# A change to a kernel

A Trainium2 kernel in raw Bass. Each change is traced through the code before it is run; then its result is given, and at the end why.

## The inputs

From the reference program:

~~~python
D_MODEL = 1024
BATCH = 1
SEQ = 256
DEPTH = 1
N_HEADS = 8
HEAD_DIM = 64
ATTN_WIDTH = N_HEADS * HEAD_DIM
ATTN_SCALE = HEAD_DIM ** -0.5
IDX_HEADS = 8
IDX_DIM = 64
IDX_SCALE = (IDX_HEADS ** -0.5) * (IDX_DIM ** -0.5)
TOPK_MAX = 256
Q_BLOCK = 128
CONV_CH = 512
CONV_WIDTH = 31
N_BRANCH = 2
N_BUCKETS = 32
MAX_DISTANCE = 128
N_EXPERTS = 32
TOP_K_EXPERTS = 4
D_EXPERT = 1024
SWIGLU_LIMIT = 7.0
SWIGLU_ALPHA = 1.702
PLE_DIM = 256
LN_EPS = 1e-5
DEEPNORM_ALPHA = (2 * DEPTH) ** 0.25
DEEPNORM_BETA = (8 * DEPTH) ** -0.25
IN_SPLITS = [ATTN_WIDTH, ATTN_WIDTH, ATTN_WIDTH, IDX_HEADS * IDX_DIM, IDX_DIM, IDX_HEADS,
             2 * CONV_CH, D_MODEL, D_MODEL]
IN_COLS = sum(IN_SPLITS)
kernel_name = "hybrid_dsa_conformer_moe_block"
_drawn_inputs = setup_inputs
def setup_inputs(seed: int = 0) -> dict:
    key = jax.random.key(seed)
    ks = jax.random.split(key, 26)
    f32 = jnp.float32
    def nrm(k, shape, fan_in, scale=1.0):
        return jax.random.normal(k, shape, f32) * (scale * fan_in ** -0.5)
    def small(k, shape, s=0.02):
        return jax.random.normal(k, shape, f32) * s
    L = DEPTH
    return {
        "x": jax.random.normal(ks[0], (BATCH, SEQ, D_MODEL), f32),
        "p": jax.random.normal(ks[1], (DEPTH, BATCH, SEQ, PLE_DIM), f32),
        "w_in": nrm(ks[2], (L, D_MODEL, IN_COLS), D_MODEL),
        "b_in": small(ks[3], (L, IN_COLS)),
        "w_o_attn": nrm(ks[4], (L, ATTN_WIDTH, D_MODEL), ATTN_WIDTH),
        "w_dw": nrm(ks[5], (L, CONV_WIDTH, CONV_CH), CONV_WIDTH),
        "b_dw": small(ks[6], (L, CONV_CH)),
        "conv_ln_g": 1.0 + small(ks[7], (L, CONV_CH)),
        "conv_ln_b": small(ks[8], (L, CONV_CH)),
        "w_o_conv": nrm(ks[9], (L, CONV_CH, D_MODEL), CONV_CH),
        "w_out": nrm(ks[10], (L, D_MODEL, D_MODEL), D_MODEL, DEEPNORM_BETA),
        "ln1_g": 1.0 + small(ks[11], (L, D_MODEL)),
        "ln1_b": small(ks[12], (L, D_MODEL)),
        "w_router": nrm(ks[13], (L, D_MODEL, N_EXPERTS), D_MODEL),
        "b_router": small(ks[14], (L, N_EXPERTS), 0.01),
        "w_gate_up": nrm(ks[15], (L, N_EXPERTS, D_MODEL, 2 * D_EXPERT), D_MODEL),
        "b_gate_up": small(ks[16], (L, N_EXPERTS, 2 * D_EXPERT)),
        "w_down": nrm(ks[17], (L, N_EXPERTS, D_EXPERT, D_MODEL), D_EXPERT, DEEPNORM_BETA),
        "b_down": small(ks[18], (L, N_EXPERTS, D_MODEL)),
        "w_ple_gate": nrm(ks[19], (L, D_MODEL, D_MODEL), D_MODEL),
        "w_ple_proj": nrm(ks[20], (L, PLE_DIM, D_MODEL), PLE_DIM, DEEPNORM_BETA),
        "ln2_g": 1.0 + small(ks[21], (L, D_MODEL)),
        "ln2_b": small(ks[22], (L, D_MODEL)),
        "rel_bias": small(ks[23], (N_BUCKETS, N_HEADS), 0.5),
    }
def setup_inputs(seed=0):
    import zlib
    import numpy as np
    out = dict(_drawn_inputs(seed))
    spreads = {}
    factors = {'b_dw': 3.281,
     'conv_ln_g': 4.217,
     'conv_ln_b': 4.547,
     'b_router': 3.382,
     'b_gate_up': 8.0,
     'b_down': 6.627,
     'ln2_g': 2.748,
     'ln2_b': 2.828}
    for name, (base, spread) in spreads.items():
        noise = np.random.default_rng([zlib.crc32(name.encode()), seed]).standard_normal(out[name].shape)
        drawn = base * np.exp(spread * noise) if base else spread * noise
        out[name] = __import__('jax').numpy.asarray(drawn.astype(out[name].dtype))
    for name, factor in factors.items():
        out[name] = (out[name] * factor).astype(out[name].dtype)
    return out
~~~

## The kernel

This version passes the check below. Parts that the changes do not touch are left out, as marked.

~~~python
import concourse.bass as bass
from concourse import mybir
from contextlib import ExitStack
import math
import numpy as np
D, S, P = 1024, 256, 128
NT = S // P
KD = D // P
H, HD = 8, 64
TOPK = min(256, S // 4)
IDX_SCALE = (8 ** -0.5) * (64 ** -0.5)
CW, CC = 31, 512
# ... lines 13 to 15 left out
NE, TOPE = 32, 4
PD = 256
CAP = 64
# ... lines 19 to 23 left out
BELOW = -3.0e38
TAKEN = -3.4e38
NOT_THERE = 3.4e38
# ... lines 27 to 32 stand in the diff
ES = 11
SLOT = 2048
PAIR = 2 * SLOT
FRONT = ([("in", QI0, 256), ("in", QI0 + 256, 256), ("in", KI0, 72)]
# ... lines 37 to 59 left out
def program(nc, x, xT, pT, w_in, bT, bki, b_in, w_oa, w_oc, w_out, dwT, convT, ln1T, ln1g, ln1b, w_r, b_r,
# ... lines 61 to 64 left out
    with ctx:
        def sb(name, shape, dt=F32):
            return ctx.enter_context(nc.sbuf_tensor(name, shape, dt))
        def sem(name):
            return ctx.enter_context(nc.semaphore(name))
        ring = sb("ring", [P, NS, SLOT])
        arena = sb("arena", [P, 31575])
        bank = [ctx.enter_context(nc.psum_tensor(f"bank{i}", [P, 512], F32)) for i in range(8)]
# ... lines 73 to 76 left out
        SC = 2048
# ... lines 78 to 88 left out
        resT = view(SC + 2048, 2048).rearrange("p (k t) -> p k t", k=KD)
# ... lines 90 to 98 left out
        act_b = h_gate
# ... lines 100 to 126 left out
        ident, upper, ones = view(o, P), view(o + 2 * P, P), view(o + 3 * P, P)
        o += 512
        pT_sb = view(o + 1879, 512).rearrange("p (k t) -> p k t", k=2)
        iota_e = view(o, NE)
# ... lines 131 to 152 left out
        need = view(o + 1716, 1)[0:MORE, :]
        pass_c = view(o + 1717, 2)[0:MORE, :]
        above, expert_no = pass_c[:, 0:1], pass_c[:, 1:2]
        place = view(o + 1719, LIST)[0:MORE, :]
# ... lines 157 to 167 left out
        more = sb("more", [1, LIST + 1], I32)
        wide = sb("wide", [1, NE], I32)
        total = [[bank[2 * t + n] for n in range(2)] for t in range(NT)]
        gate_sum, up_sum, gate_turned, up_turned = bank[4], bank[5], bank[6], bank[7]
# ... lines 172 to 178 stand in the diff
        relb_in, relb_copied = sem("relb_in"), sem("relb_copied")
        tab_out, bias_in, ln_in = sem("tab_out"), sem("bias_in"), sem("ln_in")
        bias_masked = sem("bias_masked")
# ... lines 182 to 206 left out
        mask_ready, cum_done, more_ready = sem("mask_ready"), sem("cum_done"), sem("more_ready")
        rank_done, list_done = sem("rank_done"), sem("list_done")
        wide_ready = sem("wide_ready")
# ... lines 210 to 218 left out
        t_done, t_read = sem("t_done"), sem("t_read")
        sw_step = sem("sw_step")
        sig_in, sig_out, act_ready = sem("sig_in"), sem("sig_out"), sem("act_ready")
        d_done = sem("d_done")
        rows_out = sem("rows_out")
# ... lines 224 to 231 left out
        def w_view(i):
            what, _, n = FRONT[i]
# ... lines 234 to 238 left out
        def front_used(i):
# ... lines 240 to 244 left out
            if what == "in":
                return tile_done, 2 * sum(w == "in" and b != KI0 and not V0 <= b < QI0 for w, b, _ in FRONT[:i + 1])
# ... lines 247 to 252 left out
        NMP = NG + 2
        slots, turn_of, slot_no, last_in, filled = list(range(ES)), [0] * ES, [], [], []
# ... lines 255 to 261 stand in the diff
                slots.append(i)
        def slot_of(n):
            i = slot_no[n]
            if i >= NS // 2:
                return extra[i - NS // 2]
            i = 2 * (((NF + 1) // 2 + i) % (NS // 2))
            return ring[:, i:i + 2, :].rearrange("p a d -> p (a d)")
        def load_no(e, c):
            return e * CPE + c + (1 if e >= PP_E else 0)
        def pair_source(e, c):
            if c < 4:
# ... lines 273 to 285 stand in the diff
        pple = slot_of(PP)[:, 2 * D:4 * D].rearrange("p (t d) -> p t d", t=NT)
        h_sb = slot_of(NG - 1)[:, 0:2 * D].rearrange("p (t d) -> p t d", t=NT)
        hT = slot_of(NG - 1)[:, 2 * D:4 * D].rearrange("p (k t) -> p k t", k=KD)
        x1_rows = x1.rearrange("p t (c m r) -> p t c r m", c=4, r=2)
        h_rows = h_sb.rearrange("p t (c m r) -> p t c r m", c=2, r=4)
        def pg_view(k, j):
            return slot_of(NG + k // 4)[:, (k % 4) * D + j * 256:(k % 4) * D + (j + 1) * 256]
# ... lines 293 to 295 left out
            return bank[(6, 7, 2, 3)[j]][:, 0:256]
        def turn_bank(t, j):
# ... lines 298 to 305 stand in the diff
                    mm = pe.matmul(bank[b + k // 4][:, (k % 4) * P:(k % 4 + 1) * P], x1_rows[:, t, k // 2, k % 2, :],
                                   sel[:, t, :, :], start=(t == 0), stop=(t == NT - 1))
                if k % 4 == 3:
                    mm.then_inc(gath_done, 1)
        def turn_gates(pe, of):
            for t in range(NT):
                mm = pe.transpose(up_turned[:, t * P:(t + 1) * P], of[:, t].rearrange("p h c -> p (h c)"), ident)
            return mm
        def product(pe, to, rows, w, first, last):
            for half in range(2):
                mm = pe.matmul(to[half * CAP:(half + 1) * CAP, :], rows, w[:, half * 512:(half + 1) * 512],
# ... lines 317 to 323 left out
        def down_rows(a, i, r):
            at = r * P + i * CAP
            return a[:, at:at + CAP]
        def combine(pe, q, first=False, last=False, done=None):
# ... lines 328 to 335 left out
        def bias_of(e, g, f, n):
            at = g * 8 + f
# ... lines 338 to 340 left out
        def swiglu(v, e, b, of_gate, of_up, to, two, n=None):
            r = (e if n is None else n) * 2 + b
            skip = 0 if two else 1
            if b:
                v.wait_ge(act_ready, r * 2)
# ... lines 346 to 350 left out
            for j in range(2):
                at = slice(256 * j, 256 * j + 256)
                i = nc.vector.tensor_tensor(by_bias(up[:, at], 4), by_bias(of_up[:, at], 4), bias_of(e, 1, 4 * j, 4), ALU.add)
                if j:
                    i.then_inc(t_read, 1 + skip)
                    v.wait_ge(t_read, r + 1)
# ... lines 357 to 359 left out
                else:
                    i.then_inc(selb_ready, 3)
                    v.wait_ge(selb_ready, (e if n is None else n) * 3 + 3)
# ... lines 363 to 370 left out
                nc.vector.tensor_tensor(to[:, at], up[:, at], sg[:, at], ALU.mult).then_inc(act_ready, 1 + 2 * skip * j)
# ... lines 372 to 375 left out
        def one_hot(v, first):
            nc.vector.tensor_tensor(sel[:, :, :, :],
                                    iota_c[:, 0:CAP].unsqueeze(1).unsqueeze(1).to_broadcast([P, NT, 2, CAP]),
                                    slot1[:, :, bass.ds(first, 2)].unsqueeze(3).to_broadcast([P, NT, 2, CAP]),
                                    ALU.is_equal).then_inc(sel_ready, 1)
        def gates_by_slot(v, first, n0):
            v.wait_ge(sel_ready, n0)
            for q in range(2):
                for t in range(NT):
                    nc.vector.tensor_tensor(
                        selg[:, q, t, :, :], sel[:, t, q:q + 1, :].to_broadcast([P, 2, CAP]),
                        gate[:, t, bass.ds(first + q, 1)].unsqueeze(2).to_broadcast([P, 2, CAP]),
                        ALU.mult).then_inc(selg_ready if (q, t) == (1, 1) else selg_part, 1)
# ... lines 389 to 391 left out
        def select_second(v, e, q):
            v.wait_ge(sgt_done, 3 * e + 1)
            nc.vector.tensor_tensor(sel_b, iota_c[:, CAP:WIDE].unsqueeze(1).to_broadcast([P, NT, CAP]),
                                    slot1[:, :, bass.ds(e, 1)].to_broadcast([P, NT, CAP]),
                                    ALU.is_equal).then_inc(selb_ready, 1)
# ... lines 397 to 399 left out
            for t in range(NT):
                nc.vector.tensor_tensor(
                    selg[:, q, t, :, :], sel_b[:, t, :].unsqueeze(1).to_broadcast([P, 2, CAP]),
                    gate[:, t, bass.ds(e, 1)].unsqueeze(2).to_broadcast([P, 2, CAP]),
                    ALU.mult).then_inc(selg_part if t == 0 else selb_ready, 1)
# ... lines 405 to 409 left out
        def read_flag(eng, flag, e):
            if e == 1:
                eng.wait_ge(more_out, 1)
            eng.reg_load(flag, wide[0:1, e:e + 1] if e < NE else more[0:1, LIST:LIST + 1])
        with nc.Block() as block:
            @block.sync
            def _(sp):
                what, c0, n = FRONT[0]
                for quarter in range(4):
                    ks = slice(2 * quarter, 2 * quarter + 2)
# ... lines 420 to 424 left out
                for i, (what, c0, n) in enumerate(FRONT):
                    if i == 0:
                        continue
                    if i >= NS:
                        sp.wait_ge(*front_used(i - NS))
# ... lines 430 to 433 left out
                def into_ring(n):
                    for i in (NF + 2 * n - NS + 1, NF + 2 * n - NS + 2):
                        sp.wait_ge(*front_used(i if i < NF else i - NS))
                    early(n)
                into_ring(0)
                sp.wait_ge(lg_out, 8)
                early(9)
                sp.wait_ge(pv_done, 8)
                early(6)
                into_ring(1)
                sp.wait_ge(y_out, 8)
                early(7)
                into_ring(2)
                sp.wait_ge(y_done, 16)
                sp.wait_ge(merged_ready, 8)
# ... lines 449 to 452 left out
                early(10)
                sp.wait_ge(zeroed, 2)
# ... lines 455 to 461 stand in the diff
                        load_pair(sp, n, *divmod(n - (1 if n > PP else 0), CPE))
                for m in range(2):
                    n = NG + m
                    sp.wait_ge(*pair_read(last_in[n]))
                    sp.dma_start(slot_of(n), w_pg[m * 512:(m + 1) * 512, :].rearrange("(p r) d -> p (r d)", r=4)
                                 ).then_inc(e_in[slot_no[n]], 16)
                sp.wait_ge(*pair_read(NG - 2))
                sp.dma_start(lng2, ln2g.partition_broadcast(P)).then_inc(ln_in, 16)
                sp.dma_start(lnb2, ln2b.partition_broadcast(P)).then_inc(ln_in, 16)
                sp.wait_ge(more_out, 1)
                n_more = sp.value_load(more[0:1, LIST:LIST + 1], min_val=0, max_val=LIST)
# ... lines 473 to 479 stand in the diff
                    t, at = n // 2, slice((n % 2) * 512, (n % 2 + 1) * 512)
                    sp.wait_ge(out_ready, n + 1)
                    sp.dma_start(out[t * P:(t + 1) * P, at], pge[:, t, at]).then_inc(out_done, 16)
                sp.wait_ge(out_done, 16 * 2 * NT)
            @block.gpsimd
            def _(g):
                n = Tally()
                g.memset(ident, 0.0).then_inc(pool_chain, 1)
                g.memset(upper, 1.0).then_inc(pool_chain, 1)
                g.memset(u_sb[:, :, 0:CW - 1], 0.0).then_inc(consts, 1)
                g.memset(ones, 1.0).then_inc(consts, 1)
# ... lines 491 to 522 left out
            def _(pe):
# ... lines 524 to 615 left out
                def times_values(g):
                    pe.wait_ge(pt_out, g + 2)
                    for lo, t, first, last in ((0, 0, True, True), (P, 0, True, False), (S, 1, False, True)):
                        for h in (g, g + 1):
                            a, to = (h % 2) * 64, slice(min(lo, P), min(lo, P) + P)
# ... lines 621 to 626 left out
                pe.matmul(bank[7][:, 0:2 * NE], ones, route_sum[:, :], start=True, stop=True).then_inc(sums_done, 1)
                pe.wait_ge(probs_ready, 2)
                for g in range(0, H, 2):
# ... lines 630 to 635 left out
                    if g == 4:
                        pe.wait_ge(conv_y, 1)
                        pe.matmul(bank[7][:, 0:S], ones, ch_sum, start=True, stop=True).then_inc(mean_done, 1)
                pe.wait_ge(sq_ready, 1)
                pe.wait_ge(mean_out, 1)
                pe.matmul(bank[7][:, 0:S], ones, ch_sum, start=True, stop=True).then_inc(var_done, 1)
# ... lines 642 to 692 left out
                route(0, range(KD))
                turn_res(1, 1)
                mix(1, 3, range(4))
# ... lines 696 to 704 stand in the diff
                pe.matmul(bank[6][:, NE:2 * NE], ones, mask[:, 0, 0:NE], start=False, stop=True).then_inc(cum_done, 1)
                for t in range(NT):
                    pe.matmul(bank[4][0:1, 0:NE], ones[:, 0:1], mask[:, t, 0:NE], start=(t == 0), stop=(t == NT - 1))
                for j in range(NMORE):
                    for t in range(NT):
# ... lines 710 to 725 stand in the diff
                def use_gate_up(e, q, weights, wait_xt=False):
                    def part(k, g, w):
                        return product(pe, (gate_sum, up_sum)[g], XT[:, k, q, :], w[:, g * 1024:(g + 1) * 1024],
                                       k == 0, k == KD - 1)
                    for k in range(KD - 2):
                        if k % 2 == 0:
                            w = weights(k // 2)
                        if wait_xt and k % 4 == 0:
                            pe.wait_ge((xt_half, xt_ready)[k // 4], 1)
# ... lines 735 to 740 stand in the diff
                    for g in range(2):
                        part(KD - 2, g, w[:, 0:SLOT])
                        part(KD - 1, g, w[:, SLOT:PAIR]).then_inc(gu_done, 1)
                def use_gate_up_twice(e, q, weights):
                    for k in range(KD):
                        if k % 2 == 0:
                            pair_w = weights(k // 2)
                        w = pair_w[:, k % 2 * SLOT:(k % 2 + 1) * SLOT]
                        for g, to in enumerate((gate_turned, up_turned)):
                            product(pe, to, XT_b[:, k, :], w[:, g * 1024:(g + 1) * 1024], k == 0, k == KD - 1)
                        for g, to in enumerate((gate_sum, up_sum)):
# ... lines 752 to 757 stand in the diff
                    pe.wait_ge(t_read, e * 2 + 2)
                    for i in range(2):
                        w = weights(4 + i)
                        for r in range(4):
                            if i == 0 and r % 2 == 0:
                                pe.wait_ge(act_ready, e * 4 + (1 + r // 2))
                            mm = product(pe, gate_turned, down_rows(act, i, r), w[:, r * 1024:(r + 1) * 1024],
# ... lines 765 to 783 stand in the diff
                def next_gather(e):
                    pe.wait_ge(sel_ready, e // 2 + 2)
                    gather(pe)
                def before(e):
                    if e == 0:
                        pe.wait_ge(bias_rows, 32)
                        pe.wait_ge(bias_ready, 1)
                        combine(pe, 1, first=True)
                    else:
                        rows_of(e - 1, 1 - e % 2)
# ... lines 794 to 798 left out
                def embed(e):
# ... lines 800 to 803 left out
                    for j, to in enumerate((gate_sum, up_sum)):
                        for k in range(2):
                            mm = pe.matmul(to[:, :], pT_sb[:, k, t * P:(t + 1) * P], wpp[:, k, j * 512:(j + 1) * 512],
# ... lines 807 to 811 left out
                def one_round(e):
                    q = e % 2
                    weights = lambda c: pair(load_no(e, c))
# ... lines 815 to 820 stand in the diff
                            pe.wait_ge(g2_out, 3 * e + 3)
                        elif e:
                            pe.wait_ge(rows_out, 2 * e)
                        else:
                            pe.wait_ge(more_out, 1)
                        turn(pe, rows, to).then_inc(t_done, 1 + 2 * j)
                    read_flag(pe, flag, e + 1)
                    if e == 0:
                        turn_bias(gate_sum)
                    before(e)
# ... lines 831 to 835 left out
                def two_rounds(e):
                    q = e % 2
                    weights = lambda c: pair(load_no(e, c))
# ... lines 839 to 844 stand in the diff
                    pe.wait_ge(selb_ready, 3 * e + 1)
                    for k in range(KD):
# ... lines 847 to 851 left out
                    if e:
                        pe.wait_ge(rows_out, 2 * e)
                    else:
# ... lines 855 to 864 stand in the diff
                    pe.wait_ge(t_read, 2 * e + 1)
                    pe.wait_ge(selb_ready, 3 * e + 3)
                    for t in range(NT):
                        mm = pe.transpose(gate_sum[:, t * P:(t + 1) * P],
                                          selg[:, q, t].rearrange("p h c -> p (h c)"), ident)
# ... lines 870 to 872 left out
                        next_gather(e)
                    use_down_twice(e, weights)
# ... lines 875 to 884 stand in the diff
                            pe.wait_ge(xt_ready, e // 2 + 1)
                        pe.wait_ge(selg_ready, e // 2 + 1)
                    pe.br_ne(flag, 0, f"pe_two_rounds{e}", f"pe_one_round{e}")
# ... lines 888 to 891 left out
                pe.br_ne(flag, 0, "pe_more", "pe_no_more")
# ... lines 893 to 920 left out
                with pe.Fori(0, n_more) as r:
                    e = r + NE
                    def weights(c):
                        n = NMP + c
                        pe.wait_ge(e_in[slot_no[n]], r * 16 + filled[n])
# ... lines 926 to 932 left out
                    for j, (rows, to) in enumerate(((h_gate, gate_turned), (h_up, up_turned))):
# ... lines 934 to 936 left out
                        turn(pe, rows, to).then_inc(t_done, 1 + 2 * j)
# ... lines 938 to 946 left out
            def _(a):
# ... lines 948 to 981 left out
                for half in range(2):
                    a.activation(kiT[half * 64:half * 64 + 64, :], bank[6][0:64, 0:S], ACT.Identity,
                                 bias=bki_sb[half * 64:half * 64 + 64, :]).then_inc(ki_out, 1)
# ... lines 985 to 1049 left out
                flag = a.alloc_register("act_two_rounds")
                def gates_out(e, q, of, to, skip):
                    a.wait_ge(sgt_done, e * 3 + to)
# ... lines 1053 to 1057 left out
                def rows_from(of, to):
                    a.activation(ysb, of[:, :], ACT.Identity).then_inc(rows_out, to)
# ... lines 1060 to 1065 left out
                def embedded(e):
                    if e in (PP_E, PP_E + 2):
                        t = (e - PP_E) // 2
                        for j, of in enumerate((gate_sum, up_sum)):
                            a.wait_ge(pple_done, 2 * t + j + 1)
                            a.activation(pple[:, t, j * 512:(j + 1) * 512], of[:, :], ACT.Identity).then_inc(pple_out, 1)
                def one_round(e):
                    gates_out(e, e % 2, up_turned, 3, 2)
                    sums_out(e)
                    if e == 0:
                        bias_out(gate_sum)
                    read_flag(a, flag, e + 1)
# ... lines 1078 to 1084 stand in the diff
                    gates_out(e, q, up_turned, 1, 0)
                    if e == 0:
                        bias_out(gate_turned)
# ... lines 1088 to 1090 left out
                    for j, (rows, of) in enumerate(((h_gate, gate_sum), (h_up, up_sum))):
                        a.wait_ge(gu_done, 2 * e + 1 + j)
                        a.activation(rows, of[:, :], ACT.Identity).then_inc(h_out, 1)
                    read_flag(a, flag, e + 1)
                    for j, (rows, of) in enumerate(((h_gate, gate_turned), (h_up, up_turned))):
                        a.wait_ge(t_done, 4 * e + 1 + j)
                        a.activation(rows, of[:, :], ACT.Identity).then_inc(h_out, 1)
                    sigmoid(a, e, 0, True)
# ... lines 1099 to 1108 stand in the diff
                a.br("act_experts")
                for e in range(NE):
                    nc.switch_bb(f"act_two_rounds{e}", parent=top)
# ... lines 1112 to 1114 left out
                n_more = a.value_load(more[0:1, LIST:LIST + 1], min_val=0, max_val=LIST)
                with a.Fori(0, n_more) as r:
                    e = r + NE
                    xt_out(a, r + (NE // 2 + 1))
# ... lines 1119 to 1125 stand in the diff
                for e in range(NE):
                    a.br_ne(flag, 0, f"act_two_rounds{e}", f"act_one_round{e}")
                    nc.switch_bb(f"act_one_round{e}", parent=top)
# ... lines 1129 to 1131 left out
                a.br_ne(flag, 0, "act_more", "act_last")
# ... lines 1133 to 1144 left out
            def _(v):
# ... lines 1146 to 1150 left out
                nc.vector.tensor_scalar(bq, bT_sb[:, 4:8], 0.125, None, ALU.mult).then_inc(bq_ready, 1)
# ... lines 1152 to 1155 left out
                nc.vector.tensor_scalar(wsc, wsc, IDX_SCALE, None, ALU.mult).then_inc(wi_out, 1)
# ... lines 1157 to 1181 left out
                nc.vector.tensor_scalar(amask, rest, -3.2e38, NEG, ALU.is_gt, ALU.mult).then_inc(chosen, 1)
# ... lines 1183 to 1207 left out
                for t, (lo, n) in enumerate(((0, P), (P, S))):
                    nc.vector.tensor_reduce(mx[:, t, :], logit[:, :, lo:lo + n], AX.X, ALU.max).then_inc(v_chain, 1)
                    v.wait_ge(v_chain, c.up())
                    nc.vector.tensor_scalar(mx[:, t, :], mx[:, t, :], -1.0, None, ALU.mult).then_inc(max_ready, 1)
                v.wait_ge(consts, 10)
                for half in range(2):
                    at = slice(2 * half, 2 * half + 2)
                    v.wait_ge(tile_out, 16 + 4 * half)
                    nc.vector.tensor_tensor(u_sb[:, at, CW - 1:U], cy[:, at, :], cg[:, at, :], ALU.mult).then_inc(v_chain, 1)
                    v.wait_ge(v_chain, c.up())
                    for a in (2 * half, 2 * half + 1):
                        nc.vector.tensor_scalar(cy[:, a, :], u_sb[:, a, 0:S], dw[:, a, 0:1], cv[:, 0, a:a + 1],
                                                ALU.mult, ALU.add).then_inc(v_chain, 1)
                    c.up(2)
                    base = c.n
                    with v.Fori(0, (CW - 1) // TAPS) as i:
                        for k in range(TAPS):
                            j = i * TAPS + (k + 1)
                            for a in (2 * half, 2 * half + 1):
                                v.wait_ge(v_chain, i * (2 * TAPS) + (base - 1 + a % 2 + 2 * k))
                                nc.vector.scalar_tensor_tensor(cy[:, a, :], u_sb[:, a, bass.ds(j, S)],
                                                               dw[:, a, bass.ds(j, 1)], cy[:, a, :],
                                                               ALU.mult, ALU.add).then_inc(v_chain, 1)
# ... lines 1231 to 1244 left out
                nc.vector.tensor_scalar(route_sum[:, 0:NE], bank[7][:, 0:NE], -1.0, None, ALU.mult).then_inc(v_chain, 1)
# ... lines 1246 to 1249 left out
                nc.vector.tensor_scalar(mean, bank[7][:, 0:S], 1.0 / CC, None, ALU.mult).then_inc(mean_out, 1)
# ... lines 1251 to 1254 left out
                nc.vector.tensor_tensor(cg[:, :, :], cy[:, :, :], cy[:, :, :], ALU.mult).then_inc(v_chain, 1)
                v.wait_ge(v_chain, c.up())
                sum_channels(cg, sq_ready)
                def merge(n):
                    v.wait_ge(y_done, n + 1)
                    b = bank[n % 4][:, 0:S]
                    if n < 8:
                        nc.vector.tensor_tensor(merged[:, n, :], b, sga[:, n, :], ALU.mult).then_inc(y_out, 1)
                    else:
                        m = n - 8
                        nc.vector.tensor_tensor(sgc[:, m, :], b, sgc[:, m, :], ALU.mult).then_inc(y_out, 1)
# ... lines 1266 to 1271 left out
                nc.vector.tensor_tensor(cy[:, :, :], cy[:, :, :], std.unsqueeze(1).to_broadcast([P, 4, S]),
                                        ALU.mult).then_inc(v_chain, 1)
                v.wait_ge(v_chain, c.up())
                for a in range(4):
                    nc.vector.tensor_scalar(cy[:, a, :], cy[:, a, :], cv[:, 1, a:a + 1], cv[:, 2, a:a + 1],
                                            ALU.mult, ALU.add).then_inc(norm_ready, 1)
                for n in range(8):
                    merge(n)
                    if n == 3:
                        v.wait_ge(csig_ready, 1)
                        v.wait_ge(norm_ready, 4)
                        nc.vector.tensor_tensor(cy[:, :, :], cy[:, :, :], cg[:, :, :], ALU.mult).then_inc(conv_ready, 1)
# ... lines 1284 to 1286 left out
                def residual(t, j):
                    at = slice(j * 256, (j + 1) * 256)
                    v.wait_ge(mix_done, 1 if t == 0 else 2 + j)
                    nc.vector.scalar_tensor_tensor(res[:, t, at], x_sb[:, t, at], ALPHA, mix_bank(t, j),
                                                   ALU.mult, ALU.add).then_inc(res_ready, 1)
                    v.wait_ge(res_ready, 4 * t + j + 1)
                    nc.vector.bn_stats(stats4[:, t, j, :], res[:, t, at]).then_inc(v_chain, 1)
# ... lines 1294 to 1299 left out
                def scale(t, j):
                    at = slice(j * 512, (j + 1) * 512)
                    nc.vector.scalar_tensor_tensor(x1[:, t, at], res[:, t, at], mv[:, t, 0:1], lng1[:, at],
                                                   ALU.subtract, ALU.mult).then_inc(v_chain, 1)
# ... lines 1304 to 1308 left out
                def shift(t, j):
                    at = slice(j * 512, (j + 1) * 512)
                    v.wait_ge(v_chain, c.n)
                    nc.vector.scalar_tensor_tensor(x1[:, t, at], x1[:, t, at], rstd[:, t:t + 1], lnb1[:, at],
                                                   ALU.mult, ALU.add).then_inc(x1_ready, 1)
                def pick(t):
                    v.wait_ge(rl_done, t + 1)
                    nc.vector.scalar_tensor_tensor(rl[:, t, :], route_sum[:, 0:NE], mv[:, t, 0:1], bank[t][:, 0:NE],
                                                   ALU.mult, ALU.add).then_inc(v_chain, 1)
                    v.wait_ge(v_chain, c.up())
                    nc.vector.scalar_tensor_tensor(rl[:, t, :], rl[:, t, :], rstd[:, t:t + 1], route_sum[:, NE:2 * NE],
                                                   ALU.mult, ALU.add).then_inc(v_chain, 1)
# ... lines 1321 to 1327 left out
                    nc.vector.tensor_scalar(mask[:, t, 0:NE], picked[:, t, :], TAKEN, None, ALU.is_equal
                                            ).then_inc(mask_ready, 1)
# ... lines 1330 to 1350 left out
                v.wait_ge(mask_ready, 2)
                for t in range(NT):
                    nc.vector.scalar_tensor_tensor(slot1[:, t, 0:NE], bank[6][:, t * NE:(t + 1) * NE], 1.0,
                                                   mask[:, t, 0:NE], ALU.add, ALU.mult).then_inc(v_chain, 1)
# ... lines 1355 to 1359 left out
                nc.vector.tensor_scalar(wide_f, bank[4][0:1, 0:NE], float(CAP), None, ALU.is_gt
                                        ).then_inc(wide_ready, 1)
                nc.vector.tensor_tensor(need, bank[7][0:MORE, 0:1], above, ALU.is_gt).then_inc(more_ready, 1)
                v.wait_ge(wide_ready, 1)
                nc.vector.tensor_copy(wide[:, :], wide_f).then_inc(wide_ready, 1)
                v.wait_ge(rl_exp, 1)
                nc.vector.tensor_tensor(gate[:, :, 0:NE], rl[:, :, :], mask[:, :, 0:NE], ALU.mult).then_inc(v_chain, 1)
# ... lines 1367 to 1371 left out
                nc.vector.tensor_tensor(gate[:, :, 0:NE], gate[:, :, 0:NE],
                                        rstd[:, 0:2].unsqueeze(2).to_broadcast([P, NT, NE]), ALU.mult
                                        ).then_inc(v_chain, 1)
                v.wait_ge(v_chain, c.up())
# ... lines 1376 to 1382 stand in the diff
                                      gate[:, :, 0:NE].unsqueeze(2).to_broadcast([P, NT, 2, NE])).then_inc(bias_gates, 1)
                v.wait_ge(list_done, 1)
                nc.vector.tensor_copy(more[:, :], bank[6][0:1, 3 * NE:3 * NE + LIST + 1]).then_inc(more_out, 1)
                top = nc.cur_bb
                flag = v.alloc_register("dve_two_rounds")
# ... lines 1388 to 1401 left out
                v.wait_ge(wide_ready, 2)
# ... lines 1403 to 1429 left out
                for n in range(2 * NT):
                    t, at = n // 2, slice((n % 2) * 512, (n % 2 + 1) * 512)
                    v.wait_ge(comb_done, n + 1)
                    nc.vector.scalar_tensor_tensor(h_sb[:, t, at], x1[:, t, at], ALPHA, total[t][n % 2][:, :],
                                                   ALU.mult, ALU.add).then_inc(h_ready, 1)
                c = Tally()
                for t in range(NT):
                    for j in range(4):
                        at = slice(j * 256, (j + 1) * 256)
                        v.wait_ge(pge_ready, 4 * t + j + 1)
                        v.wait_ge(pple_out, 2 * t + j // 2 + 1)
                        nc.vector.tensor_tensor(pge[:, t, at], pge[:, t, at], pple[:, t, at], ALU.mult).then_inc(t_chain, 1)
                        v.wait_ge(t_chain, c.up())
                        v.wait_ge(h_ready, 2 * t + j // 2 + 1)
                        nc.vector.tensor_tensor(pge[:, t, at], pge[:, t, at], h_sb[:, t, at], ALU.add).then_inc(t_chain, 1)
                        v.wait_ge(t_chain, c.up())
                        nc.vector.bn_stats(stats4[:, t, j, :], pge[:, t, at]).then_inc(t_chain, 1)
# ... lines 1447 to 1451 left out
                    for j in range(2):
                        at = slice(j * 512, (j + 1) * 512)
                        nc.vector.scalar_tensor_tensor(pge[:, t, at], pge[:, t, at], mv[:, t, 0:1], lng2[:, at],
                                                       ALU.subtract, ALU.mult).then_inc(t_chain, 1)
# ... lines 1456 to 1460 left out
                        nc.vector.scalar_tensor_tensor(pge[:, t, at], pge[:, t, at], rstd[:, t:t + 1], lnb2[:, at],
                                                       ALU.mult, ALU.add).then_inc(out_ready, 1)
# ... lines 1463 to 1499 left out
~~~

## The check

Each version is built for the chip and then run in the instruction-level simulator with its race detector on. The run must end, and the outputs must be finite and agree with the reference within bounds. A version can fail by a data race, a semaphore race, a deadlock, NaN or inf, wrong values, a read of memory that it has not written, or a refusal by the build. The simulator fills memory that was never written with NaN and refuses most reads of bytes that still belong to an earlier tile. The race detector takes semaphore waits and drains, with what follows from them, as order. Queue order serves between TensorE's matmuls and transposes, except in the row-tile case below; on another engine it does not order a compute instruction's write after an earlier compute instruction's read, whatever the distance. It also counts as data races, when nothing orders them, two engines on one PSUM bank and 32-partition quadrant, reads included; two matmuls from different row tiles of one tiling mode into one bank and quadrant; and two Pool instructions in which different Q7 cores both read or both write the same 16 partitions, the cores being counted from each operand's start partition. A wait on an engine's compute instruction covers its earlier compute instructions. Most reads of SBUF or PSUM bytes last written under another tensor's name are refused, padding included.

## Change 1, to the kernel above

~~~diff
--- before.py
+++ after.py
@@ -27,6 +27,7 @@
 NMORE = (S - WIDE) // CAP
 MORE = NMORE * NE
 LIST = NT * P * TOPE // CAP
+RANK = 3 * NE + LIST + 1
 Q0, K0, V0, QI0 = 0, 512, 1024, 1536
 KI0, WI0, CA0, CG0, GA0, GC0, IN_COLS = 2048, 2112, 2120, 2632, 3144, 4168, 5192
 NS = 12
@@ -172,7 +173,7 @@
         e_in = [sem(f"expert_slot{i}_in") for i in range(ES)]
         more_out = sem("more_out")
         arrived = [sem(f"slot{i}_arrived") for i in range(NS)]
-        chunk_used = sem("chunk_used")
+        chunk_used, half_used = sem("chunk_used"), sem("half_used")
         small_in, late_in = sem("small_in"), sem("late_in")
         xT_in, x_in = [sem(f"xT_in{i}") for i in range(4)], sem("x_in")
         first_in = [sem(f"first_in{i}") for i in range(4)]
@@ -255,7 +256,7 @@
         for n in range(NMP + CPE):
             i = slots.pop(0)
             last_in.append(max([m for m in range(n) if slot_no[m] == i], default=-1))
-            turn_of[i] += 1
+            turn_of[i] += 2 if n == ES else 1
             slot_no.append(i)
             filled.append(16 * turn_of[i])
             if n != PP:
@@ -273,13 +274,19 @@
                 return w_gu[bass.ds(e, 1), c * 256:(c + 1) * 256, :].rearrange("e (p r) d -> p (e r d)", r=2)
             return w_dn[bass.ds(e, 1), (c - 4) * 512:(c - 3) * 512, :].rearrange("e (p r) d -> p (e r d)", r=4)
         def load_pair(sp, n, e, c):
+            if n == ES:
+                for half in range(2):
+                    at = slice(half * SLOT, (half + 1) * SLOT)
+                    sp.wait_ge(*((chunk_used, 1) if half else (half_used, 1)))
+                    sp.dma_start(slot_of(n)[:, at], pair_source(e, c)[:, at]).then_inc(e_in[slot_no[n]], 16)
+                return
             sp.dma_start(slot_of(n), pair_source(e, c)).then_inc(e_in[slot_no[n]], 16)
         def pair_read(n):
             e, c = divmod(n - (1 if n > PP else 0), CPE)
             if c == 3:
                 return gu_done, 2 * e + 2
             if c == CPE - 1:
-                return d_done, 2 * e + 1
+                return d_done, 3 * e + 2
             return chunk_used, e * (CPE - 2) + (c + 1 if c < 4 else c)
         lng2, lnb2 = slot_of(NG - 2)[:, 0:D], slot_of(NG - 2)[:, D:2 * D]
         wpp = slot_of(PP)[:, 0:2 * D].rearrange("p (k d) -> p k d", k=2)
@@ -298,8 +305,8 @@
             return bank[((0, 1, 4, 5), (4, 5, 4, 5))[t][j]]
         def gate_bank(t, j):
             return bank[4 * t + j][:, 0:256]
-        def gather(pe, b=4, first=False):
-            for k in range(KD):
+        def gather(pe, b=4, first=False, ks=range(KD)):
+            for k in ks:
                 if first and k % 4 == 0:
                     pe.wait_ge(x1_ready, 3 + k // 4)
                 for t in range(NT):
@@ -455,7 +462,8 @@
                 for n in range(2):
                     sp.dma_start(ysb[n * CAP:n * CAP + NE, :], b_dn[:, n * 512:(n + 1) * 512]).then_inc(bias_rows, 16)
                 for n in range(ES, NG):
-                    sp.wait_ge(*pair_read(last_in[n]))
+                    if n > ES:
+                        sp.wait_ge(*pair_read(last_in[n]))
                     if n == PP:
                         sp.dma_start(wpp, w_pp.rearrange("(k p) d -> p k d", p=P)).then_inc(e_in[slot_no[n]], 16)
                     else:
@@ -473,7 +481,7 @@
                 with sp.If(n_more > 0):
                     with sp.Fori(0, n_more) as r:
                         e = sp.value_load(more[0:1, bass.ds(r, 1)], min_val=0, max_val=NE - 1)
-                        sp.wait_ge(d_done, r * 2 + (2 * NE - 1))
+                        sp.wait_ge(d_done, r * 3 + (3 * NE - 1))
                         for c in range(CPE):
                             load_pair(sp, NMP + c, e, c)
                 for n in range(2 * NT):
@@ -696,9 +704,15 @@
                 turn_res(1, 2)
                 route(1, range(4))
                 mix(1, 3, range(4, KD))
+                def keep_clock(n):
+                    for _ in range(n):
+                        pe.matmul(bank[0][:, 0:S], ident, resT[:, 0, :], start=True, stop=True)
                 route(1, range(4, 6))
                 turn_res(1, 3)
+                keep_clock(1)
                 route(1, range(6, KD))
+                pe.wait_ge(mask_ready, 1)
+                keep_clock(3)
                 pe.wait_ge(mask_ready, 2)
                 pe.matmul(bank[6][:, 0:NE], upper, mask[:, 0, 0:NE], start=True, stop=True)
                 pe.matmul(bank[6][:, NE:2 * NE], upper, mask[:, 1, 0:NE], start=True, stop=False)
@@ -710,16 +724,22 @@
                         mm = pe.matmul(bank[7][j * NE:(j + 1) * NE, 0:1], mask[:, t, 0:NE], ones[:, 0:1],
                                        start=(t == 0), stop=(t == NT - 1))
                 mm.then_inc(cum_done, 1)
+                keep_clock(1)
                 pe.wait_ge(sel_ready, 1)
-                gather(pe, 0, True)
+                gather(pe, 0, True, range(4))
+                flag = pe.alloc_register("pe_two_rounds")
+                pe.wait_ge(wide_ready, 2)
+                read_flag(pe, flag, 0)
+                gather(pe, 0, True, range(4, KD))
                 pe.wait_ge(more_ready, 1)
-                pe.matmul(bank[7][0:MORE, 1:2], upper[0:MORE, 0:MORE], need, start=True, stop=True).then_inc(rank_done, 1)
-                pe.wait_ge(more_ready, 2)
-                pe.matmul(bank[6][0:1, 3 * NE:3 * NE + LIST], expert_no, place, start=True, stop=True)
-                pe.matmul(bank[6][0:1, 3 * NE + LIST:3 * NE + LIST + 1], need, ones[0:MORE, 0:1], start=True, stop=True
-                          ).then_inc(list_done, 1)
+                pe.matmul(bank[6][0:MORE, RANK:RANK + 1], upper[0:MORE, 0:MORE], need, start=True, stop=True
+                          ).then_inc(rank_done, 1)
                 top = nc.cur_bb
-                flag = pe.alloc_register("pe_two_rounds")
+                def list_further():
+                    pe.wait_ge(more_ready, 2)
+                    pe.matmul(bank[6][0:1, 3 * NE:3 * NE + LIST], expert_no, place, start=True, stop=True)
+                    pe.matmul(bank[6][0:1, 3 * NE + LIST:3 * NE + LIST + 1], need, ones[0:MORE, 0:1], start=True,
+                              stop=True).then_inc(list_done, 1)
                 def pair(n):
                     pe.wait_ge(e_in[slot_no[n]], filled[n])
                     return slot_of(n)
@@ -735,6 +755,8 @@
                         at = slice(k % 2 * SLOT, (k % 2 + 1) * SLOT)
                         part(k, 0, w[:, at])
                         mm = part(k, 1, w[:, at])
+                        if wait_xt and k == 0:
+                            mm.then_inc(half_used, 1)
                         if k % 2 == 1:
                             mm.then_inc(chunk_used, 1)
                     w = weights(3)
@@ -752,6 +774,8 @@
                             mm = product(pe, to, XT[:, k, q, :], w[:, g * 1024:(g + 1) * 1024], k == 0, k == KD - 1)
                             if k == KD - 1:
                                 mm.then_inc(gu_done, 1)
+                        if e == 0 and k == 0:
+                            mm.then_inc(half_used, 1)
                         if k in (1, 3, 5):
                             mm.then_inc(chunk_used, 1)
                 def use_down(e, weights):
@@ -765,19 +789,23 @@
                                          (i, r) == (0, 0), (i, r) == (1, 3))
                         if i == 0:
                             mm.then_inc(chunk_used, 1)
-                    mm.then_inc(d_done, 2)
+                    mm.then_inc(d_done, 3)
                 def use_down_twice(e, weights):
-                    pe.wait_ge(t_read, 2 * e + 2)
-                    pe.wait_ge(act_ready, 4 * e + 4)
+                    pe.wait_ge(act_ready, 4 * e + 2)
                     for i in range(2):
                         w = weights(4 + i)
-                        for a, to in ((act_b, up_turned), (act, gate_turned)):
+                        first, second = (act, up_sum), (act_b, gate_turned)
+                        for a, to in ((first, second), (second, first))[i]:
+                            if i == 0 and to is gate_turned:
+                                pe.wait_ge(t_read, 2 * e + 2)
+                                pe.wait_ge(act_ready, 4 * e + 4)
                             for r in range(4):
                                 mm = product(pe, to, down_rows(a, i, r), w[:, r * 1024:(r + 1) * 1024],
                                              (i, r) == (0, 0), (i, r) == (1, 3))
+                            if i == 1:
+                                mm.then_inc(d_done, 1)
                         if i == 0:
                             mm.then_inc(chunk_used, 1)
-                    mm.then_inc(d_done, 1)
                 def rows_of(e, q, last=False, done=None):
                     pe.wait_ge(rows_out, e * 2 + 2)
                     combine(pe, q, last=last, done=done)
@@ -815,6 +843,8 @@
                     turn_gates(pe, selg[:, q]).then_inc(sgt_done, 3)
                     embedded(e)
                     use_gate_up(e, q, weights, e == 0)
+                    if e == 0:
+                        list_further()
                     for j, (rows, to) in enumerate(((h_gate, gate_turned), (h_up, up_turned))):
                         pe.wait_ge(h_out, 4 * e + 1 + j)
                         if j:
@@ -839,6 +869,7 @@
                     turn_gates(pe, selg[:, q]).then_inc(sgt_done, 1)
                     embedded(e)
                     if e == 0:
+                        list_further()
                         pe.wait_ge(more_out, 1)
                         turn_bias(gate_turned)
                         pe.wait_ge(xt_ready, 1)
@@ -855,10 +886,11 @@
                         pe.wait_ge(bias_ready, 1)
                     use_gate_up_twice(e, q, weights)
                     read_flag(pe, flag, e + 1)
-                    before(e)
                     for j, (rows, to) in enumerate(((h_gate, gate_sum), (h_up, up_sum))):
                         pe.wait_ge(h_out, 4 * e + 1 + j)
                         turn(pe, rows, to).then_inc(t_done, 1)
+                        if j == 0:
+                            before(e)
                     for j, (rows, to) in enumerate(((h_gate, gate_turned), (h_up, up_turned))):
                         pe.wait_ge(h_out, 4 * e + 3 + j)
                         turn(pe, rows, to).then_inc(t_done, 1)
@@ -875,10 +907,9 @@
                     pe.wait_ge(rows_out, 2 * e + 1)
                     pe.wait_ge(g2_out, 3 * e + 3)
                     combine(pe, 1 - q).then_inc(d_done, 1)
+                    pe.wait_ge(rows_out, 2 * e + 2)
                     if e in (PP_E, PP_E + 2):
                         embed(e)
-                pe.wait_ge(wide_ready, 2)
-                read_flag(pe, flag, 0)
                 for e in range(NE):
                     if e % 2 == 0:
                         if e:
@@ -1078,7 +1109,7 @@
                     sigmoid(a, e, 0, False)
                     next_gathered(e)
                     embedded(e)
-                    a.wait_ge(d_done, 2 * e + 2)
+                    a.wait_ge(d_done, 3 * e + 3)
                     rows_from(gate_turned, 2)
                 def two_rounds(e):
                     q = e % 2
@@ -1099,10 +1130,10 @@
                     gates_out(e, 1 - q, gate_sum, 3, 0)
                     next_gathered(e)
                     sigmoid(a, e, 1, True)
-                    a.wait_ge(d_done, 2 * e + 1)
-                    rows_from(up_turned, 1)
-                    a.wait_ge(d_done, 2 * e + 2)
+                    a.wait_ge(d_done, 3 * e + 1)
                     rows_from(gate_turned, 1)
+                    a.wait_ge(d_done, 3 * e + 3)
+                    rows_from(up_sum, 1)
                     embedded(e)
                 a.wait_ge(wide_ready, 2)
                 read_flag(a, flag, 0)
@@ -1119,7 +1150,7 @@
                     gates_out(e, 0, up_turned, 3, 2)
                     sums_out(e)
                     sigmoid(a, e, 0, False)
-                    a.wait_ge(d_done, e * 2 + 2)
+                    a.wait_ge(d_done, e * 3 + 3)
                     rows_from(gate_turned, 2)
                 a.br("act_last")
                 nc.switch_bb("act_experts", parent=top)
@@ -1376,7 +1407,7 @@
                 gates_by_slot(v, 0, 1)
                 v.wait_ge(more_ready, 1)
                 v.wait_ge(rank_done, 1)
-                nc.vector.tensor_scalar(place, iota_e[0:MORE, 0:LIST], bank[7][0:MORE, 1:2], need, ALU.is_equal, ALU.mult
+                nc.vector.tensor_scalar(place, iota_e[0:MORE, 0:LIST], bank[6][0:MORE, RANK:RANK + 1], need, ALU.is_equal, ALU.mult
                                         ).then_inc(more_ready, 1)
                 v.wait_ge(zeroed, 1)
                 nc.vector.tensor_copy(gate_rows.rearrange("p t (h c) -> p t h c", h=2)[:, :, :, 0:NE],
~~~

### Trace

1. The diff, in order.
   - `RANK = 3 * NE + LIST + 1`, a column index.
   - A new semaphore `half_used`.
   - `turn_of` grows by 2 at `n == ES`.
   - `load_pair` splits pair 11 into two DMAs. `pair_read` scales `d_done` by 3.
   - `gather` takes `ks`.
   - SP skips `pair_read` for `n == ES`. Its further-round wait is rescaled.
   - `keep_clock` multiplies into `bank[0]` from `resT`. The flag read moves forward, rank moves from bank 7 to bank 6, and `list_further` is deferred.
   - `half_used` increments are added in both gate/up forms.
   - `use_down` adds 3. `use_down_twice` uses `up_sum` and `gate_turned`, in a new order.
   - `before(e)` moves, and a `rows_out` wait is added before `embed`.
   - The ACT waits and source banks follow, and `place` reads bank 6.

2. Split load. Slots start as 0..10, so `n=11` takes the first recycled slot, 0, with `last_in` 0. Its `turn_of` goes 1 to 3, and `filled` is 48. The increments are 16 for pair 0, then 16+16 for the halves, which sum to 48. Could one half satisfy the consumer? It reaches only 32, below 48, and the full total requires every completion. That closes it.

3. Reuse of slot 0. Half 0 waits `(half_used, 1)`. In `use_gate_up`, `if wait_xt and k == 0` increments after both g parts of k=0, and those read columns 0:2048. Half 1 waits `chunk_used` 1, incremented at k=1 after columns 2048:4096. `use_gate_up_twice` increments after all four products of k=0. Exactly one variant runs for e=0. TensorE completes matmuls in order, as the Trainium skill's TensorE page states, so both halves are covered.

4. Source of pair 11: for `n <= PP`, `divmod(11, 6)` gives (1, 5), a down pair. Its merged view is [128, 4096], and each half is [128, 2048]. Destination and source columns agree. The further-round loads use `NMP + c`, not 11, so they stay whole.

5. `d_done`. One round adds 3, so round e ends at 3e+3 and ACT waits 3e+3. Two rounds: at i=1 the order is `second`, then `first`, giving 3e+1 after `gate_turned` and 3e+2 after `up_sum`; `combine` gives 3e+3. `pair_read` for the last chunk is 3e+2, after every read of weights(5). At e=31 that is 95; the further loop waits 95, then 98. A round with a single +3 jumps over 95 to 96, which satisfies it. The arithmetic closes.

6. Rank. `bank[6][0:64, 113:114]`: MORE=2*32, LIST=16, RANK=96+17=113, below 512. PE waits `more_ready` 1, after DVE's earlier bank 6 read for `slot1` and after `need` reads bank 7. DVE waits `rank_done` 1 before `place`, and the list matmuls wait `more_ready` 2, after that read. The column is written before it is read, and no bank overlap remains there.

7. Deferred list: does anything need `more_out` before it? In one round e=0, `list_further()` follows `use_gate_up`. The first write of `gate_turned` (bank 6) waits `more_out` through the `else` branch, and `read_flag(pe, flag, 1)` comes later. DVE reaches the copy after `gates_by_slot`, `place` and the bias copy; these need `sel_ready`, `rank_done` and `zeroed`. PE gives rank before the branch. In two rounds `list_further()` comes directly before `wait_ge(more_out, 1)`. No printed cycle appears.

8. Early flag. `wide_ready` 2 comes from the DVE copy after `cum_done`. It does not need the second half of `gather`. The first gather half writes bank 0, the other half bank 1, with the same eight k values as before. `read_flag` of 0 does not need `more_out`.

9. `keep_clock`. Bank 0 holds the t=0 router logits, which `pick(0)` reads. The group of three waits `mask_ready` 1, and the last one follows `mask_ready` 2; both are after `pick(0)`. Could the single matmul after `turn_res(1, 3)` overtake `pick(0)`? `turn_res` needs the last residual of t=1, and a wait on it covers earlier DVE work. Whether `pick(0)` precedes `residual(1, 3)` is in left-out lines. Likewise, whatever shares `resT` and is written after `cum_done` is left out. The printed lines prove neither order nor fault.

10. Two-round down. Act rows b=0 are complete at `act_ready` 4e+2, so writing `up_sum` is ordered after DVE read the turned up rows. Then `gate_turned` waits `t_read` 2e+2 and `act_ready` 4e+4. ACT reads `gate_turned` at 3e+1 for the second selection, matching the former act_b-first order. `up_sum` is read at 3e+3, and `embed` now waits `rows_out` 2e+2. These orders hold.

11. Another user of bank 5: `next_gather(e)` runs just before `use_down_twice` and, with b=4, writes banks 4 and 5. ACT's `next_gathered(e)` drains them before `sigmoid(a, e, 1, True)`. Formerly `act_ready` 4e+4 came first and down used banks 6 and 7. Now `act_ready` 4e+2 guards only b=0, and `up_sum` is bank 5. No printed wait orders ACT's bank 5 read before this matmul. In a two-round expert that also gathers, this is a race.

12. Is that path met? Two rounds need a count above `CAP`=64. There are 256*4/32=32 tokens per expert on average, with a spread near 5. `b_router` has spread about 0.034, small beside roughly unit logits, and `w_router` is unskewed. A count of 65 is about six spreads away. On these inputs the one-round path is expected throughout, and `n_more` is 0.

13. One-round path again: `use_down` keeps `gate_turned`, `before(e)` is unchanged, and the moved lines are those of steps 7 and 8. The riskiest executed access is the first `keep_clock` write of bank 0, presumably covered by the residual wait of `turn_res(1, 3)`. The bank 5 race would fail the check only if an overfull, gathering expert occurred. The forecast is a pass, with a data race as the main alternative.

Verdict before the run: it passes the check (chance of passing: 64 in 100).

### Result

The version passed the check.

## Why change 1 passed

A near version failed with a data race:

~~~text
PsumBankConflict: PSUM bank conflict (core 0): Activation READ(bank5) and the earlier PE WRITE(bank5) both use PSUM bank 5, partitions 0-31, and nothing orders them: the earlier instruction is PE instruction #1738 and engine Activation is only synchronized with PE instructions through #1729.
Prior Instruction I-2727 :  PE Matmult out=[dt.float32@bank5_set:[[512, 64], [1, 512]]] in=[dt.float32@ring_set+23552:[[24576, 128], [1, 512]], dt.float32@arena_set+2240:[[31575, 128], [1, 64]]] start_tensor_calc=False stop_tensor_calc=False tile_size=(128, 64) tile_position=(0, 0) 
[cut]
~~~

From that version to this one:

~~~diff
--- before.py
+++ after.py
@@ -908,4 +908,5 @@
                     pe.wait_ge(g2_out, 3 * e + 3)
                     combine(pe, 1 - q).then_inc(d_done, 1)
+                    pe.wait_ge(rows_out, 2 * e + 2)
                     if e in (PP_E, PP_E + 2):
                         embed(e)
~~~

The place most easily broken is the two-round tail. `use_down_twice` now sends `act` to `up_sum`, which is bank 5. ACT empties it last: `a.wait_ge(d_done, 3 * e + 3)`, then `rows_from(up_sum, 1)`. The `d_done` increment that releases this read comes from `combine(pe, 1 - q)`, so it cannot hold back PE work issued after it. `pe.wait_ge(rows_out, 2 * e + 2)` does, and it stands before `embed(e)` and before the next expert.

The near version lacks only that wait and met a conflict on bank 5. The message names a PE product with a 64-column operand, while `embed` uses 128 columns. The pair is therefore the next expert's gate/up product into `up_sum` against ACT's `rows_from(up_sum, 1)`: the missing wait orders only PE work after `combine` against that read. The operand `ring_set+23552` is ring slot 11, column 1024, where the first half of a k=1 up product reads. The count fits: after #1729 come two gate transposes, four k=0 matmuls and two k=1 gate matmuls, so the first k=1 up matmul is #1738.

The rule is printed in the check and in the message: two engines on one bank and quadrant need an order. The Trainium skill's PSUM page gives the same hazard on the chip, where colliding reads mostly return wrong data. The added line exists only in `two_rounds`, so the near run also shows that the inputs reach a two-round expert.

The trace in hindsight. Step 10 came nearest, with "`embed` now waits `rows_out` 2e+2", but it missed that the same wait guards the next expert's bank 5 writes. Step 12 is false: "the one-round path is expected throughout"; the near failure needs a two-round expert. Step 13 is false in "The riskiest executed access is the first `keep_clock` write of bank 0"; the executed two-round read of `up_sum` carries the near failure. Step 11's race, on a two-round expert that also gathers, stays open: the printed lines show no closing wait, the bodies around `next_gather` and `next_gathered` are partly left out, and the pass shows only that no executed path tripped it. Step 9 rested on left-out lines; the pass reports no race there. Step 12 was a guess from an average.

To carry over. When a change moves an accumulator to a PSUM bank that the next iteration writes early, check that PE waits for the evacuating engine's read after the final increment that releases it, and do not dismiss a runtime branch from average counts.
